# A change to a kernel

A Trainium2 kernel in raw Bass for eight cores. Each change is traced through the code before it is run; then its result is given, and at the end why.

## The inputs

From the reference program:

~~~python
D_MODEL = 1024
BATCH = 1
SEQ = 1024
DEPTH = 1
CTX_LEN = 256
GRID_W = 64
MLA_HEADS = 16
QK_NOPE = 64
QK_ROPE = 32
V_DIM = 64
Q_LORA = 256
KV_LORA = 128
ROPE_PAIRS = QK_ROPE // 4
ROPE_BASE = 10000.0
Q_BLOCK = 128
ATTN_SCALE = (QK_NOPE + QK_ROPE) ** -0.5
D_INNER = 2 * D_MODEL
SSM_HEAD_DIM = 64
SSM_HEADS = D_INNER // SSM_HEAD_DIM
SSM_GROUPS = 8
D_STATE = 128
D_CONV = 5
CHUNK = 128
CONV_DIM = D_INNER + 2 * SSM_GROUPS * D_STATE
D_FF = 4 * D_MODEL
N_MOD = 6
EPS = 1e-6
IN_SPLITS = (Q_LORA, KV_LORA, QK_ROPE, D_INNER, CONV_DIM, 2 * SSM_HEADS, D_MODEL, D_MODEL)
D_IN_PROJ = Q_LORA + KV_LORA + QK_ROPE + D_INNER + CONV_DIM + 2 * SSM_HEADS + 2 * D_MODEL
kernel_name = "hybrid_mla_ssd_dit_block"
~~~

The reference program's inputs, by name, type and shape, before any split over the cores:

~~~text
x: float32 [1, 1024, 1024]
c: float32 [1, 1024]
ctx: float32 [1, 256, 1024]
c_ctx: float32 [1024]
norm1_g: float32 [1, 1024]
norm2_g: float32 [1, 1024]
w_mod: float32 [1, 1024, 6144]
b_mod: float32 [1, 6144]
w_in: float32 [1, 1024, 8672]
q_a_g: float32 [1, 256]
w_uq: float32 [1, 256, 1536]
kv_a_g: float32 [1, 128]
w_ukv: float32 [1, 128, 2048]
qk_q_g: float32 [1, 96]
qk_k_g: float32 [1, 96]
conv_w: float32 [1, 5, 4096]
conv_b: float32 [1, 4096]
dt_bias: float32 [1, 2, 32]
a_log: float32 [1, 2, 32]
d_skip: float32 [1, 2, 32]
ssm_norm_g: float32 [1, 2048]
w_proj_a: float32 [1, 1024, 1024]
w_proj_b: float32 [1, 2048, 1024]
w_out: float32 [1, 1024, 1024]
w_mlp1: float32 [1, 1024, 4096]
w_mlp2: float32 [1, 4096, 1024]
~~~

## The kernel

This version passes the check below. Parts that the changes do not touch are left out, as marked.

~~~python
from contextlib import ExitStack
import numpy as np
import concourse.bass as bass
from concourse import mybir
F32 = mybir.dt.float32
F32R = mybir.dt.float32r
ALU = mybir.AluOpType
ACT = mybir.ActivationFunctionType
AX_X = mybir.AxisListType.X
CORES = 8
P = 128
D = 1024
KD = D // P
NLAT, NCTX = 1024, 256
NTOK = NLAT + NCTX
LT, CT = NLAT // P, NCTX // P
NT = LT + CT
OWN = CT
# ... lines 19 to 21 left out
HEADS, NOPE, ROPE, VD = 16, 64, 32, 64
# ... lines 23 to 26 left out
SH, GROUPS, DS = 32, 8, 128
# ... lines 28 to 30 left out
TAPS = 5
PAD = TAPS // 2
TPAD = P + 2 * PAD
# ... lines 34 to 53 left out
        self.eng, self.sem, self.n = eng, sem, 0
# ... lines 55 to 65 left out
    def sem(self, name):
        return self.nc.alloc_semaphore(name=name)
def root(pool, step, out, squares, width, minus_half):
    step(pool.tensor_scalar(squares, squares, 1.0 / width, EPS, ALU.mult, ALU.add))
# ... lines 70 to 81 left out
def norm_in(k, block, keep, hH, hL, hown, load_more, raw, raw_in, first_hi, first_lo):
# ... lines 83 to 85 left out
    with ExitStack() as st:
        sb = lambda n, s, dt=F32: k.sb(st, n, s, dt)
        sem = lambda n: k.sem("n_" + n)
# ... lines 89 to 112 left out
        def _(sp):
            sp.dma_start(cT[:], io["cvec"]).then_inc(c_in, 16)
            n_wm = t = n_front = 0
            for kind in LOADS:
# ... lines 117 to 124 left out
                else:
                    if t >= X_RING:
                        sp.wait_ge(turned, KD // 2 * ((t - X_RING) // 2 + 1))
                    src = io["ctx"][t * P:(t + 1) * P] if t < CT else io["x"][(t - CT) * P:(t - CT + 1) * P]
# ... lines 129 to 188 left out
        def _(dve):
# ... lines 190 to 192 left out
            dve.tensor_reduce(sel[:], ident.rearrange("p (j s) -> p s j", j=P // QUAD)[:, 0:2], AX_X, ALU.add).then_inc(sel_ok, 1)
# ... lines 194 to 198 left out
            def scale(t):
# ... lines 200 to 202 left out
            scale(0)
            scale(1)
# ... lines 205 to 210 left out
            step_v(dve.tensor_tensor(modT[:], raw_mod, bcast(bT[:].unsqueeze(2), 2 * KD, 2), ALU.add))
            s = modT[:, KD:]
            step_v(dve.tensor_scalar(s, s, 1.0, None, ALU.add))
            dve.tensor_tensor(s, s, bcast(n1[:].unsqueeze(2), KD, 2), ALU.mult).then_inc(mod_ok, 1)
            n_.scale = scale
# ... lines 216 to 229 left out
        def evac_a(act, r):
# ... lines 231 to 234 left out
            for bank in (0, 2):
                act.wait_ge(turned, KD // 2 * r + bank + 1)
                for kt in (2 * bank, 2 * bank + 1):
                    ins = act.activation(hT[:, r % H_RING, kt], turned_part(kt), ACT.Identity, scale=modT[:, KD + kt, s:s + 1], bias=modT[:, kt, s:s + 1])
            ins.then_inc(ev_a, 1)
        def evac_v(dve, r):
# ... lines 241 to 244 left out
            for bank in (1, 3):
                dve.wait_ge(turned, KD // 2 * r + bank + 1)
                for kt in (2 * bank, 2 * bank + 1):
                    ins = dve.tensor_scalar(hT[:, r % H_RING, kt], turned_part(kt), modT[:, KD + kt, s:s + 1], modT[:, kt, s:s + 1], ALU.mult, ALU.add)
# ... lines 249 to 288 left out
def item_of(g, what):
    return SMALL_ITEMS + CQ_ITEMS + GROUP_ITEMS * g + ("xs0", "xs1", "B", "z0", "z1").index(what)
def slot_of(i):
    return min(i, 2) if i < SMALL_ITEMS + CQ_ITEMS + 1 else (i - 2) % FRONT_SPLIT
def before_in_slot(i):
    return i - 1 if i < SMALL_ITEMS + CQ_ITEMS + 1 else i - 5 if i < SMALL_ITEMS + CQ_ITEMS + 3 else i - FRONT_SPLIT
def job_of(g, ct, seg=0):
    return JOB_GROUP + JOBS_PER_GROUP * g + len(SEGS) * ct + seg
def turn_numbers():
    order = [("ckv", 0, j) for j in range(3)]
    for it in range(GROUPS):
        if it >= 1:
            order += [("B", it - 1, j) for j in range(3)]
        if it >= 2:
            order.append(("u", it - 2, 0))
        order += [("xs0", it, j) for j in range(3)] + [("xs1", it, j) for j in range(3)]
    order += [("B", GROUPS - 1, j) for j in range(3)] + [("u", GROUPS - 2, 0), ("u", GROUPS - 1, 0)]
    return {x: n for n, x in enumerate(order)}
TURN = turn_numbers()
def ssd_params(k, st):
    sb = lambda n, s: k.sb(st, n, s)
    return ([sb(n, [P, 2 * SH]) for n in ("bias", "nega")]
            + [sb("skip2", [P, 2, SH]), sb("conv", [P, GROUPS, 4, TAPS + 1]), sb("gains", [P, GROUPS, 2]), sb("gT", [P, 3]), sb("gr", [P, ROPE])])
def load_params(k, act, params, par_in):
    io = k.io
    bias, nega, skip2, conv, gains, gT, gr = params
    loads = [(dst, src.partition_broadcast(P)) for dst, src in (
        (bias[:], io["dt_bias"]), (nega[:], io["a_log"]), (skip2[:].rearrange("p d h -> p (d h)"), io["d_skip"]), (gr[:], io["k_rope_gain"]))]
    for dst, src in loads + [(conv[:], io["conv"]), (gains[:], io["ssm_gain"]), (gT[:], io["c_gain"])]:
        act.dma_start(dst, src).then_inc(par_in, 16)
def ssd(k, block, norm, params, par_in, keep, hH, hL, hown, cqT, ckvT, kr, uT, raw, raw_in, wH, wL, hi_ok, lo_ok):
    nc, io, last = k.nc, k.io, Handed()
    const, eps = keep["const"], keep["eps"]
    bias, nega, skip2, conv, gains, gT, gr = params
    ident = const[:, K_IDENT:K_IDENT + P]
    masks = const[:, K_MASKS:K_EDGE].rearrange("p (m n) -> p m n", m=4)
    edge = const[:, K_EDGE:K_SCAN].rearrange("p (s t x) -> p s t x", s=2, t=NT)
    scan = const[:, K_SCAN:K_ALL]
    N = NT * 2 * SH
    with ExitStack() as st:
        sb = lambda n, s, dt=F32: k.sb(st, n, s, dt)
        sem = lambda n: k.sem("s_" + n)
        xw = sb("xw", [P, XW_RING, 2 * GC])
        tk = sb("tk", [P, NT, GC + DS])
        wc = sb("wc", [P, KD, P])
        ones = sb("ones", [P, P])
        skip = sb("skip", [P, SH])
        W = sb("W", [P, NT, 2, SH])
        DT, EA = (sb(n, [P, 2, SH]) for n in ("DT", "EA"))
        DA = [sb(n, [P, 2, SH], F32R) for n in ("DAH", "DAL")]
        ends = sb("ends", [P, 2, P], F32R)
        pre = sb("pre", [P, NT, TPAD])
        cv = sb("cv", [P, 2, NTOK])
        preC = sb("preC", [P, TPAD])
        cvC = sb("cvC", [P, P])
        H = sb("H", [P, 2 * GC])
        EC = sb("EC", [P, R * P])
        both = sb("both", [P, 2, R * P])
        sr = [sb(n, [P, 2, R * P], F32R) for n in ("srH", "srL")]
        cbm = ones
        xo = sb("xo_s", [P, GC])
        t1 = sb("t1", [P, 2, GC])
        xd = sb("xd", [P, GC])
        zs = sb("zs", [P, 2, GC])
        u = sb("u", [P, GC])
        ss = sb("ss_s", [P, 3, 2 * NT + 1])
        ssu = sb("ss_u", [P, 3])
        ps = k.banks(st, "ps_ssd")
        v, m, e, l, u_t, dA = (tk[:].rearrange("p t n -> p (t n)")[:, j * N:(j + 1) * N] for j in range(6))
        cs = xw[:].rearrange("p s n -> p (s n)")[:, 0:NT * KV_W].rearrange("p (t n) -> p t n", t=NT)
        cq = xw[:].rearrange("p s n -> p (s n)")[:, NT * KV_W:NT * KV_W + QL]
        cvf = cv[:].rearrange("p a n -> p (a n)")
        ka, kb = (cvf[:, j * LT * ROPE:(j + 1) * LT * ROPE].rearrange("p (t x) -> p t x", t=LT) for j in range(2))
        rope = cvf[:, 2 * LT * ROPE:4 * LT * ROPE].rearrange("p (a t x) -> p a t x", a=2, t=LT)
        junk = t1[:, 0]
        wc_in, rope_in, cq_mm, cq_ev, first_used = sem("wc_in"), sem("rope_in"), sem("cq_mm"), sem("cq_ev"), sem("first_used")
        ring_mm, ring_ev, dt_ev = sem("ring_mm"), sem("ring_ev"), sem("dt_ev")
# ... lines 366 to 372 stand in the diff
        usq_ok, rs_ok, un_ok, z_mm, z_ev, pads = sem("usq_ok"), sem("rs_ok"), sem("un_ok"), sem("z_mm"), sem("z_ev"), sem("pads")
        chain_v, chain_a, chain_p = sem("chain_v"), sem("chain_a"), sem("chain_p")
        h = (hH, hL)
        w = (wH, wL)
        def piece(i, k_rows):
            return [t[:, slot_of(i)].rearrange("p (k n) -> p k n", k=k_rows) for t in w]
        def wait_piece_used(eng, i):
            if i == 0:
                eng.wait_ge(first_used, 1)
            elif i < SMALL_ITEMS:
                eng.wait_ge(ring_mm, NT)
            elif i < SMALL_ITEMS + CQ_ITEMS:
                eng.wait_ge(cq_mm, i - SMALL_ITEMS + 1)
            else:
                g, j = divmod(i - SMALL_ITEMS - CQ_ITEMS, GROUP_ITEMS)
                if j < 3:
                    eng.wait_ge(ring_mm, job_of(g, j, len(SEGS) - 1) + 1)
                else:
                    eng.wait_ge(z_mm, g + 1)
        def per_head(ap, n=R):
# ... lines 393 to 398 stand in the diff
        def _(sp):
            def load(i):
                sp.wait_ge(lo_ok, i - FRONT_RAW + 1)
                sp.dma_start(raw[:, i % FRONT_RAW], io["w_front"][i]).then_inc(raw_in[i % FRONT_RAW], 16)
            for g in range(GROUPS):
                for what in ("xs0", "xs1", "B"):
                    load(item_of(g, what))
                if g >= 1:
                    sp.wait_ge(ring_mm, job_of(g - 1, 3) + 1)
                else:
                    norm.wait_left(sp)
                sp.dma_start(wc[:].rearrange("p k n -> p (k n)"), io["w_c"][g]).then_inc(wc_in, 16)
                for what in ("z0", "z1"):
                    load(item_of(g, what))
        @block.tensor
        def _(pe):
            def ring(n):
                if n >= 3:
                    if n - 3 < NT:
                        pe.wait_ge(dt_ev, n - 2)
                    else:
                        pe.wait_ge(ring_ev, n - 3 - NT + 1)
                return ps[:, n % 3]
            def turn_bank(*job):
                n = TURN[job]
                if n >= 2:
                    pe.wait_ge(turn_ev, n - 1)
                return ps[:, 4 + n % 2]
            def small_part(t, a, b, halves=range(2)):
                for half, kk in ((half, kk) for half in halves for kk in range(KD // 2)):
                    k_all = half * KD // 2 + kk
                    ins = pe.matmul(ps[:, t % 3, 0:SMALL_W], h[a][:, k_all, t * P:(t + 1) * P], piece(half, KD // 2)[b][:, kk],
                                    start=k_all == 0 and (a, b) == SMALL_PARTS[0], stop=k_all == KD - 1 and (a, b) == SMALL_PARTS[-1])
                return ins
            def cq_own(half):
                if half == 0:
                    norm.wait_split(pe, OWN // 2)
                pe.wait_ge(lo_ok, SMALL_ITEMS + half + 1)
                wp = piece(SMALL_ITEMS + half, KD // 2)
                for kk in range(KD // 2):
                    k_all = half * KD // 2 + kk
                    for a, b in PARTS:
                        ins = pe.matmul(ps[:, 3, 0:QL], h[a][:, k_all, OWN * P:(OWN + 1) * P], wp[b][:, kk],
                                        start=k_all == 0 and (a, b) == PARTS[0], stop=k_all == KD - 1 and (a, b) == PARTS[-1])
                ins.then_inc(cq_mm, 1)
            def small():
                last = len(RANGES) - 1
                for r, (t0, t1) in enumerate(RANGES):
                    for t in (t0, t1 - 1):
                        norm.wait_rounded(pe, t)
                        ring(t)
                        if r < last or t == t0:
                            if t == 0:
                                pe.wait_ge(hi_ok, SMALL_ITEMS)
                            small_part(t, *SMALL_PARTS[0])
                            if t == 0:
                                pe.wait_ge(lo_ok, SMALL_ITEMS)
                            small_part(t, *SMALL_PARTS[1])
                        if t == (t1 - 1 if r == 0 else t0) and r < last:
                            norm.turn_pair(r + 1)
                    norm.wait_split(pe, r)
                    if r < last:
                        for t in (t0, t1 - 1):
                            small_part(t, *SMALL_PARTS[2]).then_inc(ring_mm, 1)
                        if r >= last - CQ_ITEMS:
                            cq_own(r - last + CQ_ITEMS)
                    else:
                        small_part(t0, *SMALL_PARTS[2]).then_inc(ring_mm, 1)
                        for halves in ((0,), (1,)):
                            for a, b in SMALL_PARTS:
                                ins = small_part(t1 - 1, a, b, halves)
                            ins.then_inc(first_used if halves == (0,) else ring_mm, 1)
            def stream(g, ct, segs=SEG_ALL):
                i = item_of(g, ("xs0", "xs1", "B")[ct])
                pe.wait_ge(lo_ok, i + 1)
                wp = piece(i, KD)
                for seg in segs:
                    tok, width = SEGS[seg]
                    o = ring(job_of(g, ct, seg))
# ... lines 478 to 504 left out
            def turn_compressed():
                pe.wait_ge(sc_ok, 1)
                for j in range(3):
# ... lines 508 to 512 left out
                    ins.then_inc(turn_mm, 1)
# ... lines 514 to 521 left out
            def turn_rows(g, ct, cuts=TURN_ALL):
                what = ("xs0", "xs1", "B")[ct]
                pe.wait_ge(xb_ok, 4 * g + ct + 1)
                row = cv[:, (3 * g + ct) % 2]
                for j in cuts:
# ... lines 527 to 530 left out
                    ins.then_inc(turn_mm, 1)
            def state(g, begin=0, end=len(STATE_TILES)):
                if g >= 1 and begin == 0:
                    pe.wait_ge(t1_ok, g)
                for n in range(begin, end):
                    t = STATE_TILES[n]
                    if n == 0 or t in (TURN_CUTS[1][0], TURN_CUTS[2][0]):
                        j = [a <= t < b for a, b in TURN_CUTS].index(True)
                        pe.wait_ge(turn_ev, TURN["B", g, j] + 1)
# ... lines 540 to 551 left out
            def own_states(g):
                pe.wait_ge(xb_ok, 4 * g + 4)
                if g >= 1:
                    pe.wait_ge(cbm_ok, g)
                pe.matmul(ps[:, 3, GC:GC + P], cv[:, (3 * g + 2) % 2, OWN * P:(OWN + 1) * P], cvC[:], start=True, stop=True).then_inc(cb_mm, 1)
# ... lines 557 to 559 left out
                ins.then_inc(yo_mm, 1)
            def own_y(g):
                pe.wait_ge(ec_ok, g + 1)
                pe.wait_ge(xo_ok, g + 1)
                for r in range(R):
                    ins = pe.matmul(ps[:, 7, r * P:(r + 1) * P], EC[:, r * P:(r + 1) * P], xo[:, r // 2 * P:(r // 2 + 1) * P], start=True, stop=True)
                ins.then_inc(y_mm, 1)
            def turn_u(g):
                pe.wait_ge(un_ok, g + 1)
                o = turn_bank("u", g, 0)
                for c in range(2):
                    ins = pe.transpose(o[:, c * P:(c + 1) * P], u[:, c * P:(c + 1) * P], ident)
                ins.then_inc(turn_mm, 1)
            small()
            for g in range(GROUPS):
                stream(g, 0, (0, 1))
                if g >= 1:
                    turn_rows(g - 1, 2, (0, 1))
                stream(g, 0, (2,))
                if g >= 1:
                    turn_rows(g - 1, 2, (2,))
                    state(g - 1, 0, STATE_FIRST)
                stream(g, 1, (0,))
                if g >= 1:
                    state(g - 1, STATE_FIRST)
                if g >= 2:
                    turn_u(g - 2)
                stream(g, 1, (1, 2))
                if g == 0:
                    turn_compressed()
                    decays()
                if g >= 1:
                    own_decays(g - 1)
                    own_states(g - 1)
                turn_rows(g, 0, (0, 1))
                stream(g, 2, (0,))
                turn_rows(g, 0, (2,))
                stream(g, 2, (1, 2))
                if g == GROUPS - 1:
                    z_own(g)
                c_own(g)
                if g >= 1:
                    own_y(g - 1)
                turn_rows(g, 1, (0, 1))
                if g < GROUPS - 1:
                    z_own(g)
                turn_rows(g, 1, (2,))
            last.turn_rows, last.state, last.own_decays, last.own_states, last.own_y, last.turn_u = turn_rows, state, own_decays, own_states, own_y, turn_u
        @block.scalar
        def _(act):
            step = Chain(act, chain_a)
            def hi(i):
                act.wait_ge(raw_in[i % FRONT_RAW], 16 * (i // FRONT_RAW + 1))
                if i >= FRONT_SPLIT:
                    wait_piece_used(act, before_in_slot(i))
                act.activation(wH[:, slot_of(i)], raw[:, i % FRONT_RAW], ACT.Copy).then_inc(hi_ok, 1)
            def rows_in(g, ct, segs=SEG_ALL):
                for seg in segs:
                    tok, width = SEGS[seg]
                    n = job_of(g, ct, seg)
                    act.wait_ge(ring_mm, n + 1)
                    if seg == 0 and (g or ct):
                        act.wait_ge(conv_ok, 4 * g + ct if ct else 4 * g - 1)
                    act.activation(pre[:, tok // P:(tok + width) // P, PAD:PAD + P],
                                   ps[:, n % 3, 0:width].rearrange("p (t n) -> p t n", n=P), ACT.Copy).then_inc(ring_ev, 1)
            def c_in(g):
                n = job_of(g, 3)
                act.wait_ge(ring_mm, n + 1)
                if g >= 1:
                    act.wait_ge(conv_ok, 4 * g)
                act.activation(preC[:], ps[:, n % 3, 0:TPAD], ACT.Copy).then_inc(ring_ev, 1)
            def state_out(g):
                act.wait_ge(st_mm, len(STATE_TILES) * (g + 1))
# ... lines 633 to 638 stand in the diff
                act.activation(row, row, ACT.Silu).then_inc(xb_ok, 1)
            def turned(*job):
                n = TURN[job]
                act.wait_ge(turn_mm, n + 1)
                return ps[:, 4 + n % 2]
            def rows_turned(g, ct, cuts=TURN_ALL):
                what = ("xs0", "xs1", "B")[ct]
                if g == 0 and ct == 0:
                    act.wait_ge(tab_ok, 1)
                if g >= 1 and ct == 0:
                    act.wait_ge(xd_ok, g)
                if g >= 1 and ct == 2:
                    act.wait_ge(st_mm, len(STATE_TILES) * g)
                for j in cuts:
                    t0, t1_ = TURN_CUTS[j]
                    o = turned(what, g, j)
                    act.activation(tk[:, t0:t1_, ct * P:(ct + 1) * P], o[:, 0:(t1_ - t0) * P].rearrange("p (t n) -> p t n", n=P),
                                   ACT.Copy).then_inc(turn_ev, 1)
            def compressed_squares(begin, end):
                act.wait_ge(dt_ev, NT)
                kinds = ((KVL, 0), (ROPE, KVL))
                for t in range(begin, end):
                    for j, (width, c0) in enumerate(kinds):
                        step(act.activation(junk[:, 0:width], cs[:, t, c0:c0 + width], ACT.Square, accum_out=ss[:, 0, j * NT + t:j * NT + t + 1]))
            def compressed_norm():
                step(act.activation(junk, cq, ACT.Square, accum_out=ss[:, 0, 2 * NT:]))
                for cols, width in ((slice(0, NT), KVL), (slice(NT, 2 * NT), ROPE), (slice(2 * NT, 2 * NT + 1), QL)):
                    step(act.activation(ss[:, 1, cols], ss[:, 0, cols], ACT.Ln, bias=eps[:], scale=1.0 / width))
                act.activation(ss[:, 2], ss[:, 1], ACT.Exp, scale=-0.5).then_inc(rs_c, 1)
            def compressed_out():
                for j in range(3):
                    o = turned("ckv", 0, j)
                    n_kv = min(4, NT - 4 * j)
                    ins = act.activation(ckvT[:, 4 * j * P:(4 * j + n_kv) * P], o[:, 0:n_kv * P], ACT.Copy, scale=gT[:, 2:3])
                    for c in range(4 - n_kv):
                        ins = act.activation(cqT[:, c], o[:, (n_kv + c) * P:(n_kv + c + 1) * P], ACT.Copy, scale=gT[:, c:c + 1])
                    ins.then_inc(turn_ev, 1)
            def tables():
                for d in range(2):
                    act.wait_ge(dec_mm, d + 1)
                    act.activation(W[:, :, d], ps[:, 6 + d, 0:NT * SH].rearrange("p (c h) -> p c h", c=NT), ACT.Exp)
                    act.activation(EA[:, d], ps[:, 6 + d, NT * SH:(NT + 1) * SH], ACT.Exp).then_inc(act_ok, 1)
            def own_decay(g):
                act.wait_ge(seg_mm, g + 1)
                if g >= 1:
                    act.wait_ge(y_mm, g)
                act.activation(EC[:], ps[:, 7], ACT.Exp).then_inc(e_ok, 1)
            def masked(g, part):
                if g == 0:
                    act.wait_ge(dve_ok, 2)
                else:
                    act.wait_ge(seg_mm, g)
                for d in range(2):
                    mask = masks[:, (UP, LOW)[d]]
                    for r in range(R):
                        ins = act.activation(sr[part][:, d, r * P:(r + 1) * P], mask, ACT.Copy, scale=DA[part][:, d, g * R + r:g * R + r + 1].bitcast(F32))
                ins.then_inc(sr_ok, 1)
            def own_norm(g):
                act.wait_ge(u_ok, g + 1)
                if g >= 1:
                    act.wait_ge(un_ok, g)
                act.activation(junk, u[:], ACT.Square, accum_out=ssu[:, 0:1]).then_inc(usq_ok, 1)
            def u_out(g):
                o = turned("u", g, 0)
                for c in range(2):
                    ins = act.activation(uT[:, 2 * g + c], o[:, c * P:(c + 1) * P], ACT.Copy, scale=gains[:, g, c:c + 1])
                ins.then_inc(turn_ev, 1)
            def z_in(g):
                act.wait_ge(z_mm, g + 1)
                if g >= 2:
                    act.wait_ge(u_ok, g - 1)
                act.activation(zs[:, g % 2], ps[:, 3, 0:GC], ACT.Silu).then_inc(z_ev, 1)
            for r in range(len(RANGES)):
                norm.evac_a(act, r)
                norm.rounded(act, r)
                for t in range(2, 6) if r == 0 else range(*RANGES[r + 2]) if r + 2 < len(RANGES) else ():
                    norm.square(t)
                if r == 0:
                    for i in range(SMALL_ITEMS, SMALL_ITEMS + CQ_ITEMS):
                        act.wait_ge(lo_ok, i - FRONT_RAW + 1)
                        act.dma_start(raw[:, i % FRONT_RAW], io["w_front"][i]).then_inc(raw_in[i % FRONT_RAW], 16)
                if r == 1:
                    hi(2)
                if r == 3:
                    hi(3)
            hi(item_of(0, "xs0"))
            norm.wait_left(act)
            act.dma_start(rope, io["rope"]).then_inc(rope_in, 16)
            act.wait_ge(par_in, 16 * len(params))
            act.activation(nega[:], nega[:], ACT.Exp).then_inc(act_ok, 1)
            act.wait_ge(dve_ok, 1)
            act.activation(e, e, ACT.Exp).then_inc(act_ok, 1)
            act.wait_ge(act_ok, 2)
            act.activation(l, e, ACT.Ln, bias=1.0).then_inc(act_ok, 1)
            act.wait_ge(cq_mm, CQ_ITEMS)
            act.activation(cq, ps[:, 3, 0:QL], ACT.Copy).then_inc(cq_ev, 1)
            act.wait_ge(cq_ev, 1)
            hi(item_of(0, "xs1"))
            hi(item_of(0, "B"))
            compressed_squares(0, NT // 2)
            rows_in(0, 0, (0,))
            compressed_squares(NT // 2, NT)
            compressed_norm()
            for g in range(GROUPS):
                if g >= 1:
                    rows_in(g, 0, (0,))
                rows_in(g, 0, (1,))
                if g >= 1:
                    rows_turned(g - 1, 2, (0, 1))
                rows_in(g, 0, (2,))
                if g >= 1:
                    rows_turned(g - 1, 2, (2,))
                hi(item_of(g, "z0"))
                if g >= 1:
# ... lines 753 to 764 stand in the diff
                    own_decay(g - 1)
                rows_turned(g, 0, (0, 1))
                silu(g, 1)
                rows_in(g, 2, (0,))
                rows_turned(g, 0, (2,))
                masked(g, 0)
                rows_in(g, 2, (1,))
                masked(g, 1)
# ... lines 773 to 778 stand in the diff
                rows_turned(g, 1, (2,))
                if g + 1 < GROUPS:
                    hi(item_of(g + 1, "xs1"))
                    hi(item_of(g + 1, "B"))
                silu(g, 2)
                silu(g, 3)
                if g >= 1:
                    own_norm(g - 1)
            last.rows_turned, last.own_decay, last.own_norm, last.u_out, last.state_out = rows_turned, own_decay, own_norm, u_out, state_out
        @block.vector
        def _(dve):
            step = Chain(dve, chain_v)
            four = lambda a: a.rearrange("p (c d h) -> p c d h", c=NT, d=2)
            def small_out(t):
                dve.wait_ge(ring_mm, t + 1)
                o = ps[:, t % 3]
                dve.tensor_copy(cs[:, t], o[:, 0:KV_W])
                dve.tensor_tensor(v[:, t * 2 * SH:(t + 1) * 2 * SH], o[:, KV_W:KV_W + 2 * SH], bias[:], ALU.add).then_inc(dt_ev, 1)
            def tables_first():
                dve.wait_ge(dt_ev, NT)
                step(dve.tensor_scalar(m, v, 0.0, None, ALU.max))
                step(dve.tensor_scalar(e, v, -1.0, None, ALU.mult))
                dve.tensor_tensor(e, e, v, ALU.min).then_inc(dve_ok, 1)
                dve.wait_ge(act_ok, 1)
                step(dve.tensor_scalar(nega[:], nega[:], -1.0, None, ALU.mult))
                for d, end in enumerate((SLOW, SUP)):
                    dve.tensor_copy(ends[:, d], masks[:, end])
                dve.tensor_tensor(skip[:], skip2[:, 0], skip2[:, 1], ALU.add)
                dve.wait_ge(act_ok, 2)
                step(dve.tensor_scalar(u_t, e, 1.0, -1.0, ALU.add, ALU.add))
                step(dve.tensor_scalar(v, u_t, 0.0, None, ALU.is_equal))
                step(dve.tensor_tensor(u_t, u_t, v, ALU.add))
                step(dve.reciprocal(u_t, u_t))
                dve.wait_ge(act_ok, 3)
                step(dve.tensor_tensor(l, l, v, ALU.add))
                step(dve.tensor_tensor(l, l, e, ALU.mult))
                step(dve.tensor_tensor(l, l, u_t, ALU.mult))
                step(dve.tensor_tensor(m, l, m, ALU.add))
                step(dve.tensor_tensor(dA.rearrange("p (c h) -> p c h", c=NT), m.rearrange("p (c h) -> p c h", c=NT),
                                       bcast(nega[:].unsqueeze(1), NT, 2 * SH), ALU.mult))
                step(dve.tensor_tensor(per_head(e, 2 * NT), per_head(dA, 2 * NT), bcast(scan.unsqueeze(2), 2 * NT, SH), ALU.mult))
                step(dve.memset(u_t, 0.0))
                total, over = four(e), four(u_t)
                fwd = [t for t in reversed(STATE_TILES)]
                bwd = [t for t in STATE_TILES if t > OWN] + [0, 1]
                for n in range(1, len(STATE_TILES)):
                    for d, order in enumerate((fwd, bwd)):
                        ins = dve.tensor_tensor(over[:, order[n], d], over[:, order[n - 1], d], total[:, order[n - 1], d], ALU.add)
                    step(ins)
                dve.tensor_copy(DT[:], four(m)[:, OWN])
                step(dve.tensor_copy(DA[0][:], four(dA)[:, OWN]))
                split(dve, DA[1][:], four(dA)[:, OWN], DA[0][:]).then_inc(dve_ok, 1)
            def compressed_scale():
                dve.wait_ge(rs_c, 1)
                dve.tensor_tensor(cs[:, :, 0:KVL], cs[:, :, 0:KVL], bcast(ss[:, 2, 0:NT].unsqueeze(2), NT, KVL), ALU.mult)
                dve.tensor_scalar(cq, cq, ss[:, 2, 2 * NT:], None, ALU.mult).then_inc(sc_ok, 1)
                step(dve.tensor_tensor(kr[:], cs[:, :, KVL:], bcast(ss[:, 2, NT:2 * NT].unsqueeze(2), NT, ROPE), ALU.mult))
                step(dve.tensor_tensor(kr[:], kr[:], bcast(gr[:].unsqueeze(1), NT, ROPE), ALU.mult))
                dve.wait_ge(rope_in, 16)
                dve.tensor_tensor(ka, kr[:, CT:], rope[:, 0], ALU.mult)
                halves = lambda a: a.rearrange("p t (x h y) -> p (t x) h y", x=2, h=2)
                for hf in range(2):
                    step(dve.tensor_tensor(halves(kb)[:, :, hf], halves(kr[:, CT:])[:, :, 1 - hf], halves(rope[:, 1])[:, :, hf], ALU.mult))
                step(dve.tensor_tensor(kr[:, CT:], ka, kb, ALU.add))
            def tables_last():
                dve.wait_ge(act_ok, 5)
                flat = W[:].rearrange("p c d h -> p (c d h)")
# ... lines 846 to 866 stand in the diff
                        step(ins)
                ins.then_inc(conv_ok, 1)
            def own_masked(g):
                dve.wait_ge(cb_mm, g + 1)
                if g >= 1:
                    dve.wait_ge(ec_ok, g)
                dve.tensor_copy(cbm[:], ps[:, 3, GC:GC + P]).then_inc(cbm_ok, 1)
            def own_coefficients(g):
                dve.wait_ge(cbm_ok, g + 1)
                dve.wait_ge(e_ok, g + 1)
                dve.wait_ge(mix_ok, g + 1)
                step(dve.tensor_tensor(EC[:], EC[:], both[:, 0], ALU.mult))
                dve.tensor_tensor(per_head(EC[:]), per_head(EC[:]), bcast(cbm[:].unsqueeze(1), R, P), ALU.mult).then_inc(ec_ok, 1)
                dve.wait_ge(yo_mm, g + 1)
                if g >= 1:
                    dve.wait_ge(s2_ok, g)
                for d in range(2):
                    ins = dve.tensor_tensor(per_head(t1[:, d]), per_head(ps[:, 6, d * GC:(d + 1) * GC]),
                                            bcast(EA[:, d, g * R:(g + 1) * R].unsqueeze(2), R, HP), ALU.mult)
                ins.then_inc(t1_ok, 1)
            def own_gated(g):
                dve.wait_ge(y_mm, g + 1)
                dve.wait_ge(s2_ok, g + 1)
                if g >= 1:
                    dve.wait_ge(turn_mm, TURN["u", g - 1, 0] + 1)
                quads = lambda a: a.rearrange("p (a q x) -> p a q x", a=R // 2, x=HP)
                dve.tensor_tensor(quads(u[:]), y_cols(ps[:, 7]), quads(xd[:]), ALU.add).then_inc(y_read, 1)
                dve.wait_ge(y_read, g + 1)
                dve.wait_ge(z_ev, g + 1)
                dve.tensor_tensor(u[:], u[:], zs[:, g % 2], ALU.mult).then_inc(u_ok, 1)
            def own_scaled(g):
                dve.wait_ge(rs_ok, g + 1)
                dve.tensor_scalar(u[:], u[:], ssu[:, 1:2], None, ALU.mult).then_inc(un_ok, 1)
            dve.wait_ge(par_in, 16 * len(params))
            norm.evac_v(dve, 0)
            norm.first_lo(dve, 1)
            norm.left(dve, 0)
            for t in range(*RANGES[1]):
                norm.scale(t)
            for r in range(1, len(RANGES)):
                norm.evac_v(dve, r)
                if r + 1 < len(RANGES):
                    for t in range(*RANGES[r + 1]):
                        norm.scale(t)
                for t in range(*RANGES[r - 1]):
                    small_out(t)
                norm.left(dve, r)
            for t in range(*RANGES[-1]):
                small_out(t)
            norm.wait_left(dve)
            dve.memset(ones[:], 1.0).then_inc(ones_ok, 1)
            dve.memset(pre[:, 0, 0:PAD], 0.0)
            dve.memset(pre[:, 1, PAD + P:], 0.0).then_inc(pads, 1)
            tables_first()
            compressed_scale()
            for g in range(GROUPS):
                convolve(g, 0)
                if g >= 1:
                    own_masked(g - 1)
                else:
                    tables_last()
                convolve(g, 1)
                if g >= 1:
                    own_coefficients(g - 1)
                convolve(g, 2)
                if g >= 1:
                    own_gated(g - 1)
                convolve(g, 3)
                if g >= 1:
                    own_scaled(g - 1)
            last.own_masked, last.own_coefficients, last.own_gated, last.own_scaled = own_masked, own_coefficients, own_gated, own_scaled
        @block.gpsimd
        def _(pool):
            step = Chain(pool, chain_p)
# ... lines 941 to 943 left out
            def halos(g, ct):
                pool.wait_ge(ring_ev, job_of(g, ct, len(SEGS) - 1) + 1 - NT)
                if g == 0 and ct == 0:
                    pool.wait_ge(pads, 1)
                last, first, n = slice(P, P + PAD), slice(PAD, 2 * PAD), NT - 1
                pool.tensor_tensor(pre[:, CT + 1:, 0:PAD], pre[:, CT:n, last], edge[:, 0, CT + 1:], ALU.mult)
                pool.tensor_tensor(pre[:, CT, 0:PAD], pre[:, n, last], edge[:, 0, CT], ALU.mult)
                pool.tensor_tensor(pre[:, 1, 0:PAD], pre[:, 0, last], edge[:, 0, 1], ALU.mult)
                pool.tensor_tensor(pre[:, CT:n, PAD + P:], pre[:, CT + 1:, first], edge[:, 1, CT:n], ALU.mult)
                pool.tensor_tensor(pre[:, n, PAD + P:], pre[:, CT, first], edge[:, 1, n], ALU.mult)
                pool.tensor_tensor(pre[:, 0, PAD + P:], pre[:, 1, first], edge[:, 1, 0], ALU.mult).then_inc(halo_ok, 1)
            def halos_c(g):
                pool.wait_ge(ring_ev, job_of(g, 3) + 1 - NT)
                pool.tensor_tensor(preC[:, 0:PAD], preC[:, 0:PAD], edge[:, 0, OWN], ALU.mult)
                pool.tensor_tensor(preC[:, PAD + P:], preC[:, PAD + P:], edge[:, 1, OWN], ALU.mult).then_inc(halo_ok, 1)
            def weighted(g):
                for j in range(3):
                    pool.wait_ge(turn_ev, TURN["xs1", g, j] + 1)
# ... lines 962 to 979 left out
            def mixed(g):
# ... lines 981 to 986 left out
                pool.tensor_tensor(both[:, 0], both[:, 0], both[:, 1], ALU.add).then_inc(mix_ok, 1)
            def own_sum(g):
                pool.wait_ge(t1_ok, g + 1)
                pool.wait_ge(xd_ok, g + 1)
                step(pool.tensor_tensor(xd[:], xd[:], t1[:, 0], ALU.add))
                pool.tensor_tensor(xd[:], xd[:], t1[:, 1], ALU.add).then_inc(s2_ok, 1)
# ... lines 993 to 1003 left out
            for g in range(GROUPS):
# ... lines 1005 to 1018 left out
                if g + 1 < GROUPS:
                    lo(item_of(g + 1, "xs0"))
                halos_c(g)
                if g + 1 < GROUPS:
                    lo(item_of(g + 1, "xs1"))
# ... lines 1024 to 1029 left out
        def wait_over(eng):
            eng.wait_ge(turn_ev, TURN["u", GROUPS - 1, 0] + 1)
# ... lines 1032 to 1070 left out
def attention(k, block, mixer, keep, cqT, ckvT, kr, attT, modrows, tail_raw, tail_in):
# ... lines 1072 to 1074 left out
    with ExitStack() as st:
        sb = lambda n, s, dt=F32: k.sb(st, n, s, dt)
        sem = lambda n: k.sem("a_" + n)
# ... lines 1078 to 1286 left out
        def _(act):
# ... lines 1288 to 1306 left out
            def query_rstd():
                act.wait_ge(qred_ok, 1)
                for cols, width in ((slice(0, HEADS), NOPE), (slice(HEADS, 2 * HEADS), ROPE)):
                    ins = act.activation(ssq[:, 1, cols], ssq[:, 0, cols], ACT.Ln, bias=eps[:], scale=1.0 / width)
                step(ins)
                act.activation(ssq[:, 0], ssq[:, 1], ACT.Exp, scale=-0.5).then_inc(qrs_ok, 1)
            def key_rstd(p):
                act.wait_ge(red_ok, p + 1)
                act.wait_ge(kst_ok, p)
                step(act.activation(ssk[:, 0], ssk[:, 0], ACT.Ln, bias=eps[:], scale=1.0 / NOPE))
                act.activation(ssk[:, 1], ssk[:, 0], ACT.Exp, scale=-0.5).then_inc(rs_ok, 1)
# ... lines 1318 to 1322 left out
            def q_turned(j):
                o = taken(act, "qturn", j)
                act.activation(QT[0:QKD, 4 * j:4 * j + 4], o[0:QKD].rearrange("p (h n) -> p h n", h=4), ACT.Copy, scale=gT[0:QKD, 0:1]).then_inc(ev_a, 1)
            def key_turned(p, h, j):
                o = taken(act, "turn", p, h, j)
                t0, t1 = SCORE_CUTS[j]
                act.activation(KT[0:QKD, p % 2, h, t0 * P:t1 * P], o[0:QKD, 0:(t1 - t0) * P], ACT.Copy, scale=gT[0:QKD, 1:2]).then_inc(ev_a, 1)
            def probabilities(p, x):
# ... lines 1331 to 1335 left out
                act.activation(pT[:, n % PT_RING, 0:width], ps[:, 5 + n % 2, 0:width], ACT.Exp, scale=SCALE).then_inc(exp_ok, 1)
            def late_product(n, i):
# ... lines 1338 to 1341 left out
                act.activation(prod[:, i], late[:, x % LATE_RING, 0], ACT.Copy, scale=act_c[:, 2 * i, 0:1]).then_inc(prod_ok, 1)
# ... lines 1343 to 1388 left out
        def _(dve):
# ... lines 1390 to 1392 left out
            for h in range(2):
                dve.tensor_copy(kst[:, :, h, NOPE:], kr[:])
# ... lines 1395 to 1400 left out
            def q_reduce():
                rows2 = sqq.rearrange("p (h x) -> p h x", h=HEADS)
                dve.wait_ge(qsq_ok, 1)
                dve.tensor_reduce(ssq[:, 0, 0:HEADS], rows2[:, :, 0:NOPE], AX_X, ALU.add)
                dve.tensor_reduce(ssq[:, 0, HEADS:], rows2[:, :, NOPE:], AX_X, ALU.add).then_inc(qred_ok, 1)
# ... lines 1406 to 1412 left out
            def q_scale():
# ... lines 1414 to 1421 left out
                dve.tensor_tensor(rot, qa, qb, ALU.add).then_inc(q_ok, 1)
                dve.wait_ge(q_ok, 1)
            def key_reduce(p):
# ... lines 1425 to 1427 left out
                dve.tensor_reduce(ssk[:, 0], sq[:].rearrange("p (n x) -> p n x", x=NOPE), AX_X, ALU.add).then_inc(red_ok, 1)
# ... lines 1429 to 1446 left out
            def late_product(n, i):
                x = LATE_ITEMS * n + i
                dve.wait_ge(prod_ok, x + 1)
                dve.scalar_tensor_tensor(prod[:, i], late[:, x % LATE_RING, 1], act_c[:, 2 * i + 1, 0:1], prod[:, i], ALU.mult, ALU.add).then_inc(both_ok, 1)
            def late_row(n):
# ... lines 1452 to 1454 left out
                dve.tensor_tensor(modrows[:, n], o, modrows[:, n], ALU.add).then_inc(ev_v, 1)
# ... lines 1456 to 1513 left out
        def _(pool):
# ... lines 1515 to 1535 left out
            def late_part(n):
                if n >= 1:
                    pool.wait_ge(job_mm, AJOB["late", n - 1] + 1)
                for i in range(1, LATE_ITEMS):
# ... lines 1540 to 1542 left out
                    pool.tensor_tensor(part, prod[:, 0] if i == 1 else part, prod[:, i], ALU.add).then_inc(part_ok, 1)
# ... lines 1544 to 1591 left out
def tail(k, block, mixer, att, keep, hown, uT, attT, modrows, raw_kept, raw_in):
# ... lines 1593 to 1595 left out
    with ExitStack() as st:
        sb = lambda n, s, dt=F32: k.sb(st, n, s, dt)
        sem = lambda n: k.sem("e_" + n)
# ... lines 1599 to 1795 left out
        def _(dve):
# ... lines 1797 to 1833 left out
            step(dve.tensor_scalar(scale2, scale2, 1.0, None, ALU.add))
            step(dve.tensor_tensor(scale2, scale2, n2[:], ALU.mult))
            for half in range(HALVES):
# ... lines 1837 to 1840 left out
                dve.tensor_tensor(mg[:, cols], mg[:, cols], sig[:, 2 + half], ALU.add).then_inc(mg_ok, 1)
# ... lines 1842 to 1846 left out
            for half in range(HALVES):
# ... lines 1848 to 1851 left out
                dve.tensor_tensor(x1[:, cols], x1[:, cols], xo[:, cols], ALU.add).then_inc(x1_ok, 1)
# ... lines 1853 to 1857 left out
            for half in range(HALVES):
                cols = slice(half * 512, half * 512 + 512)
                dve.scalar_tensor_tensor(mg[:, cols], mg[:, cols], ss[:, 2:3], shift2[:, cols], ALU.mult, ALU.add).then_inc(xn_ok, 1)
# ... lines 1861 to 1877 left out
            for half in range(HALVES):
                cols = slice(half * 512, half * 512 + 512)
                step(dve.tensor_tensor(mg[:, cols], ps[:, 4 + half], gate2[:, cols], ALU.mult))
                dve.tensor_tensor(x1[:, cols], x1[:, cols], mg[:, cols], ALU.add).then_inc(out_ok, 1)
        @block.gpsimd
        def _(pool):
            step = Chain(pool, chain_p)
            pool.wait_ge(sqr_ok, 2)
            step(pool.tensor_tensor(ss[:, 0:1], ss[:, 0:1], ss[:, 1:2], ALU.add))
            root(pool, step, ss[:, 2:3], ss[:, 0:1], D, keep["minus_half"]).then_inc(rs_ok, 1)
def build(nc, io):
    k = Ctx(nc, io)
    with ExitStack() as top:
# ... lines 1891 to 1894 left out
        kr = k.sb(top, "kr", [P, NT, ROPE])
        uT = k.sb(top, "uT", [P, 2 * GROUPS, P])
        params, params_in = ssd_params(k, top), k.sem("s_par_in")
        with nc.Block() as block:
            with ExitStack() as st:
# ... lines 1900 to 1911 left out
                mixer = ssd(k, block, norm, params, params_in, keep, hH, hL, hown, cqT, ckvT, kr, uT, raw, raw_in, wH, wL, hi_ok, lo_ok)
# ... lines 1913 to 1916 left out
            att = attention(k, block, mixer, keep, cqT, ckvT, kr, attT, modrows, tail_raw, tail_in)
# ... lines 1918 to 1920 left out
def _constants(core):
# ... lines 1922 to 1928 left out
    edge[0, 1:CT] = edge[1, :CT - 1] = 1
    scan[:CT] = 1
    for j, c in enumerate(chunk):
        edge[0, CT + j], edge[1, CT + j] = c > 0, c < LT - 1
        scan[CT + j] = c < own, c > own
# ... lines 1934 to 1979 left out
def _handed(x, mirrored):
# ... lines 1981 to 1989 left out
    cw = x["conv_w"][0][turn].T.reshape(4 * GROUPS, P, TAPS)
    conv = np.concatenate([cw, x["conv_b"][0].reshape(4 * GROUPS, P, 1)], -1)
    tiles = np.stack([np.stack([conv[2 * g], conv[2 * g + 1], conv[2 * GROUPS + g], conv[3 * GROUPS + g]], 0) for g in range(GROUPS)], 0)
    return {
        "w_front": np.concatenate(front, 0),
        "conv": np.ascontiguousarray(tiles.transpose(2, 0, 1, 3)),
# ... lines 1996 to 2019 left out
~~~

## The check

Each version is built for the chip and then run in the instruction-level simulator with its race detector on. The run must end, and the outputs must be finite and agree with the reference within bounds. A version can fail by a data race, a semaphore race, a deadlock, NaN or inf, wrong values, a read of memory that it has not written, or a refusal by the build. The simulator fills memory that was never written with NaN and refuses most reads of bytes that still belong to an earlier tile.

## Change 1, to the kernel above

~~~diff
--- before.py
+++ after.py
@@ -366,7 +366,7 @@
         turn_mm, turn_ev = sem("turn_mm"), sem("turn_ev")
         dve_ok, act_ok, dec_mm, tab_ok, rs_c, sc_ok, ones_ok = (
             sem(n) for n in ("dve_ok", "act_ok", "dec_mm", "tab_ok", "rs_c", "sc_ok", "ones_ok"))
-        halo_ok, conv_ok, xb_ok = sem("halo_ok"), sem("conv_ok"), sem("xb_ok")
+        halo_ok, tap_ok, conv_ok, xb_ok = sem("halo_ok"), sem("tap_ok"), sem("conv_ok"), sem("xb_ok")
         xw_ok, st_mm, xd_ok, xo_ok, mix_ok, sr_ok, h_ok = (sem(n) for n in ("xw_ok", "st_mm", "xd_ok", "xo_ok", "mix_ok", "sr_ok", "h_ok"))
         seg_mm, e_ok, cb_mm, cbm_ok, ec_ok = (sem(n) for n in ("seg_mm", "e_ok", "cb_mm", "cbm_ok", "ec_ok"))
         yo_mm, t1_ok, s2_ok, y_mm, y_read, u_ok = (sem(n) for n in ("yo_mm", "t1_ok", "s2_ok", "y_mm", "y_read", "u_ok"))
@@ -393,6 +393,8 @@
             return ap.rearrange("p (r x) -> p r x", r=n)
         def y_cols(ap):
             return ap.rearrange("p (a q x) -> p a q x", a=R // 2, x=HP)[:, :, 0:4:3]
+        def row_tiles(g, ct):
+            return cv[:, (3 * g + ct) % 2].rearrange("p (t n) -> p t n", n=P)
         def group_heads(tab, g):
             return tab[:, :, g * R:(g + 1) * R]
         @block.sync
@@ -633,6 +635,16 @@
                 if g >= 1:
                     act.wait_ge(yo_mm, g)
                 act.activation(H[:], ps[:, 6], ACT.Copy).then_inc(h_ok, 1)
+            def first_tap(g, ct):
+                act.wait_ge(halo_ok, 4 * g + ct + 1)
+                if ct == 0 and g >= 1:
+                    act.wait_ge(turn_mm, TURN["xs1", g - 1, 2] + 1)
+                if ct == 1 and g >= 1:
+                    act.wait_ge(cb_mm, g)
+                if ct == 2:
+                    act.wait_ge(turn_mm, TURN["xs0", g, 2] + 1)
+                cw = conv[:, g, ct]
+                act.activation(row_tiles(g, ct), pre[:, :, 0:P], ACT.Identity, scale=cw[:, 0:1], bias=cw[:, TAPS:TAPS + 1]).then_inc(tap_ok, 1)
             def silu(g, ct):
                 act.wait_ge(conv_ok, 4 * g + ct + 1)
                 row = cv[:, (3 * g + ct) % 2] if ct < 3 else cvC[:]
@@ -753,12 +765,14 @@
                     state_out(g - 1)
                 if g == 0:
                     compressed_out()
+                first_tap(g, 0)
                 silu(g, 0)
                 rows_in(g, 1, (0,))
                 if g >= 2:
                     u_out(g - 2)
                 rows_in(g, 1, (1, 2))
                 hi(item_of(g, "z1"))
+                first_tap(g, 1)
                 if g == 0:
                     tables()
                 if g >= 1:
@@ -773,6 +787,7 @@
                 rows_in(g, 2, (2,))
                 if g + 1 < GROUPS:
                     hi(item_of(g + 1, "xs0"))
+                first_tap(g, 2)
                 c_in(g)
                 rows_turned(g, 1, (0, 1))
                 z_in(g)
@@ -846,21 +861,16 @@
                 step(dve.tensor_tensor(flat, flat, m, ALU.mult))
                 dve.tensor_tensor(per_head(flat, 2 * NT), per_head(flat, 2 * NT), bcast(scan.unsqueeze(2), 2 * NT, SH), ALU.mult).then_inc(tab_ok, 1)
             def convolve(g, ct):
-                dve.wait_ge(halo_ok, 4 * g + ct + 1)
+                cw = conv[:, g, ct]
                 if ct == 3:
+                    dve.wait_ge(halo_ok, 4 * g + 4)
                     if g >= 1:
                         dve.wait_ge(yo_mm, g)
                     out, tap_at = cvC[:], lambda j: preC[:, j:j + P]
+                    step(dve.tensor_scalar(out, tap_at(0), cw[:, 0:1], cw[:, TAPS:TAPS + 1], ALU.mult, ALU.add))
                 else:
-                    if ct == 0 and g >= 1:
-                        dve.wait_ge(turn_mm, TURN["xs1", g - 1, 2] + 1)
-                    if ct == 1 and g >= 1:
-                        dve.wait_ge(cb_mm, g)
-                    if ct == 2:
-                        dve.wait_ge(turn_mm, TURN["xs0", g, 2] + 1)
-                    out, tap_at = cv[:, (3 * g + ct) % 2].rearrange("p (t n) -> p t n", n=P), lambda j: pre[:, :, j:j + P]
-                cw = conv[:, g, ct]
-                step(dve.tensor_scalar(out, tap_at(0), cw[:, 0:1], cw[:, TAPS:TAPS + 1], ALU.mult, ALU.add))
+                    dve.wait_ge(tap_ok, 3 * g + ct + 1)
+                    out, tap_at = row_tiles(g, ct), lambda j: pre[:, :, j:j + P]
                 for tap in range(1, TAPS):
                     ins = dve.scalar_tensor_tensor(out, tap_at(tap), cw[:, tap:tap + 1], out, ALU.mult, ALU.add)
                     if tap < TAPS - 1:
~~~

### Trace

1. Hunks in order.
- 366: new semaphore `tap_ok`.
- 393: helper `row_tiles(g, ct)`, a view of `cv[:, (3 * g + ct) % 2]` as [P, NT, P].
- 633: ACT `first_tap(g, ct)` waits on `halo_ok` and on `turn_mm` or `cb_mm`, reads `pre[:, :, 0:P]` and `conv`, writes `cv`, and increments `tap_ok`.
- 753: calls `first_tap(g, 0)` before `silu(g, 0)`, and `first_tap(g, 1)` after `hi(item_of(g, "z1"))`.
- 773: calls `first_tap(g, 2)` before `c_in(g)`.
- 846: DVE `convolve` loses its first `tensor_scalar` and its halo, `turn_mm` and `cb_mm` waits for ct 0 to 2, and waits `tap_ok >= 3 * g + ct + 1` instead. ct 3 keeps its own first tap.

2. Counting `tap_ok`. Three increments per group, in the order ct 0, 1, 2. At g=0 the waits are 1, 2, 3; at g=4 they are 13, 14, 15; at g=7 they are 22, 23, 24, which equals the total of 24. ACT is the only incrementer, so the counts match.

3. Operand legality. Input, output, scale and bias are all in SBUF. `scale=cw[:, 0:1]` and `bias=cw[:, TAPS:TAPS + 1]` are [P, 1] pointers. The activation computes `func(scale * in + bias)`, which with Identity is tap 0 plus bias, the same arithmetic that was removed. The shapes are [P, 10, 128] on both sides. `conv` arrives by DMA under `par_in`, and ACT executes `act.wait_ge(par_in, 16 * len(params))` before the group loop. Both operands are closed by that line.

4. Does `pre` get overwritten while the tap reads it? The next writer is `rows_in`, also on ACT, whose seg 0 waits `conv_ok`: for (0, 1) value 1, for (4, 1) value 17, for (7, 2) value 30. That increment comes from `convolve`, which first waited for the tap's completion. Halo writes on Pool come after the next `ring_ev`, so after that too. The forward direction is `halo_ok`: 1 at (0, 0), 18 at (4, 1), 31 at (7, 2), with `halos` itself behind `ring_ev`. No race on `pre`.

5. Earlier users of the `cv` slots. Rows are numbered 3g+ct modulo 2. Row 3g replaces row 3g-2 (xs1 of g-1), and the moved wait `TURN["xs1", g - 1, 2] + 1` covers its last transpose. Row 3g+1 replaces B of g-1, read by the B transposes and by the `own_states` matmul; `cb_mm >= g` is the increment of that matmul, and the B transposes precede it in PE order, where matmuls complete in program order. Row 3g+2 replaces xs0 of g, covered by `TURN["xs0", g, 2] + 1`. Steady state is covered.

6. At g=0 there is no earlier row in slots 0 and 1, so what occupied those bytes? `cvf` is `cv` flattened, 2 * 1280 = 2560 floats per partition. `ka` is floats 0 to 255, `kb` 256 to 511 (LT * ROPE = 256 each), and `rope` 512 to 1023. `first_tap(0, 0)` writes `cv[:, 0]`, floats 0 to 1279, so it covers all three.

7. Who uses those regions? ACT issues `act.dma_start(rope, io["rope"]).then_inc(rope_in, 16)`. DVE in `compressed_scale` does `dve.wait_ge(rope_in, 16)`, writes `ka` from `rope[:, 0]`, writes `kb` from `rope[:, 1]`, and finally adds `ka` and `kb` into `kr[:, CT:]`. Before the change `convolve(0, 0)` followed on DVE itself, and its first write came after the final `step(...)`. That ordering is what the engine move puts in question.

8. Does any wait on ACT stand in for it? Before `first_tap(0, 0)` ACT runs `compressed_out()`, which needs `turn_mm` 1 to 3. PE's `turn_compressed` waits `sc_ok >= 1`. The increment of `sc_ok` hangs on `dve.tensor_scalar(cq, cq, ...)`, before the two `kr` multiplies and before everything on `rope`, `ka` and `kb`. So that path reaches only the front part of `compressed_scale`.

9. Does `halo_ok >= 1` stand in for it? `halos(0, 0)` waits `ring_ev` for the three xs0 segments, which ACT produced, and `pads`, which DVE incremented before `tables_first`. Pool lines 1005 to 1018 are left out. The DVE lines between the `sc_ok` increment and `convolve(0, 0)` increment nothing but, through `step`, the DVE's own `chain_v`. Old `convolve(0, 0)` needed the halos first, so Pool could not have waited there on its `conv_ok`. The printed DVE side offers no normal handshake for the rope work's end.

10. Does ACT wait on `rope_in`? No printed line of ACT does; only DVE waits on it. The `rope` DMA write and the tap's write to floats 512 to 1023 are therefore also unordered, although the DMA is issued much earlier and issuing gives no completion order.

11. Could timing keep them apart? After `sc_ok`, DVE has two [P, 320] multiplies, one 256-wide multiply, two 128-wide and one 256-wide add. ACT meanwhile waits for PE transposes and makes several copies. DVE may well be done first, which would leave values correct, yet nothing orders the accesses. An ACT write against DVE reads and writes of the same SBUF bytes is an unsynchronised hazard between independent engines.

12. Deadlock at `first_tap(g, 0)`: it stands directly before `silu(g, 0)`, whose `conv_ok` wait already depended on the same halo and `turn_mm` conditions. At g=0 `rows_in(0, 0)` is complete by then. Nothing new blocks.

13. Deadlock at `first_tap(g, 1)`, g=1: `cb_mm >= 1` needs PE `own_states(0)`, which waits `xb_ok >= 4`, given by `silu(0, 3)` in the earlier trip. PE's `own_decays(0)` comes before it and is left out; its printed consumer `own_decay` is later on ACT, and the `masked` tables were written in trip 0. For g=7, `cbm_ok >= 6` comes from `own_masked(5)` in trip 6. No printed cycle.

14. Deadlock at `first_tap(g, 2)`: `turn_rows(g, 0, (2,))` precedes `stream(g, 2, (1, 2))` on PE, and ACT has run `rows_in(g, 2, (2,))` already. Where Pool places `halos(g, 2)` is left out, so nothing is claimed beyond this.

15. Weighing. Steady-state reuse is guarded and counts are right. The fault is the first write of `cv[:, 0]` at g=0: moved to ACT, it lost the order that the DVE's `step(...)` waits gave and that protected `rope`, `ka` and `kb`, and `sc_ok` is posted too early to replace it. No value need be wrong on a given schedule, but a race detector should report the unordered overlap, in the first group, before any possible later symptom. Forecast: a data race.

Verdict before the run: it fails with a data race (chance of passing: 6 in 100).

### Result

The version failed with a data race.

~~~text
RaceCondition: Single-core race (core 0)
WRITE(cv) without proper synchronization with prior op READ(cv) which is DVE instruction #112, but this WRITE is only synchronized with DVE instructions through #109.
Prior Instruction I-4720 : DVE TensorTensor wait:S[s_rope_in]>=16 out=[dt.float32@cv_set:[[2560, 128], [1, 256]]] in=[dt.float32@kr_set+64:[[320, 128], [1, 256]], dt.float32@cv_set+512:[[2560, 128], [1, 256]]] op=AluOpType.mult 
Current Instruction I-3703 : ACT Activation wait:S[s_halo_ok]>=1 out=[dt.float32@cv_set:[[2560, 128], [1, 1280]]] in=[dt.float32@pre_set:[[1320, 128], [132, 10], [1, 128]], dt.float32@conv_set+5:[[192, 128], [1, 1]], dt.float32@conv_set:[[192, 128], [1, 1]], 0] func=ActivationFunctionType.Identity  update:S[s_tap_ok]++1
~~~

## Trying a fix

Steps 7 to 9 found it: ACT I-3703 overwrites `ka`, DVE #112 (I-4720, `ka` from `rope`) is unordered, and ACT knows DVE only through #109. The repair must hand ACT the completion of the last add, which follows every use of `ka`, `kb` and `rope`.

~~~diff
--- before.py
+++ after.py
@@ -368,4 +368,5 @@
             sem(n) for n in ("dve_ok", "act_ok", "dec_mm", "tab_ok", "rs_c", "sc_ok", "ones_ok"))
         halo_ok, tap_ok, conv_ok, xb_ok = sem("halo_ok"), sem("tap_ok"), sem("conv_ok"), sem("xb_ok")
+        rot_ok = sem("rot_ok")
         xw_ok, st_mm, xd_ok, xo_ok, mix_ok, sr_ok, h_ok = (sem(n) for n in ("xw_ok", "st_mm", "xd_ok", "xo_ok", "mix_ok", "sr_ok", "h_ok"))
         seg_mm, e_ok, cb_mm, cbm_ok, ec_ok = (sem(n) for n in ("seg_mm", "e_ok", "cb_mm", "cbm_ok", "ec_ok"))
@@ -637,4 +638,6 @@
                 act.activation(H[:], ps[:, 6], ACT.Copy).then_inc(h_ok, 1)
             def first_tap(g, ct):
+                if g == 0 and ct == 0:
+                    act.wait_ge(rot_ok, 1)
                 act.wait_ge(halo_ok, 4 * g + ct + 1)
                 if ct == 0 and g >= 1:
@@ -855,5 +858,6 @@
                 for hf in range(2):
                     step(dve.tensor_tensor(halves(kb)[:, :, hf], halves(kr[:, CT:])[:, :, 1 - hf], halves(rope[:, 1])[:, :, hf], ALU.mult))
-                step(dve.tensor_tensor(kr[:, CT:], ka, kb, ALU.add))
+                dve.tensor_tensor(kr[:, CT:], ka, kb, ALU.add).then_inc(rot_ok, 1)
+                dve.wait_ge(rot_ok, 1)
             def tables_last():
                 dve.wait_ge(act_ok, 5)
~~~

`rot_ok` gains its single count when the final add completes, after DVE has waited for `rope_in` and used `rope`, `ka` and `kb`; ACT waits before overwriting them. The DVE wait keeps the ordering that `step` gave. ACT has already issued the `rope` load and finished `compressed_norm`, so the new wait closes no cycle. The remaining risk is a left-out Pool wait ahead of `halos(g, 1)` or `halos(g, 2)` that the earlier taps could block; a pass is likely. Chance of passing: 88 in 100.

The patched version passed the check.

The run confirms that `rot_ok` on the final add orders ACT's first write of `cv[:, 0]` behind the rope work, and the check reported no other fault; the patched version was not run on a chip. The forecast's doubt about left-out Pool waits did not come true in the simulator. This cures the fault. It gives up the overlap of the g=0, ct=0 first tap with the rope work; separate scratch for `ka`, `kb` and `rope` could keep that overlap if SBUF has room for it, which was not tried.

## Why change 1 failed

The deciding rule is from the overview page of the Trainium skill: engines run in parallel and only a semaphore orders them. Before the change the first tap was a DVE instruction behind `compressed_scale()`, whose last instruction went through `step(...)`, so the DVE's own chain protected the aliased bytes. A chip has the same unordered overlap; an early tap would corrupt `kr`. Whether timing hides it there was not run.

The trace in hindsight. The forecast for the change was right, and by the real cause. Steps 6 to 9 decided it, and they hold: the alias, the lost DVE order, `sc_ok` posted too early, and no other printed handshake.

Step 13 is brief at g=7: for `first_tap(7, 1)`, `cb_mm >= 7` needs `own_states(6)`, which also waits `xb_ok >= 28`, given by `silu(6, 3)` in trip 6, which the step does not name.

Steps 9, 13 and 14 touched left-out Pool and PE lines. The patched version's pass settles the open doubts of steps 13 and 14 for the simulator: no deadlock, and no other race reported.

To carry over. When the first write of a buffer moves to another engine, list every view that aliases the buffer and check, for the first trip separately, that a semaphore incremented after the last use of those views reaches the new engine.
